# Reworked start-up and final phases: identity load, x-tile norm/transpose pipeline, conv PSUM order and a ten-slot output ring

A Trainium2 kernel in raw Bass for eight cores, reviewed for correctness before it was run.

## The reference

~~~python
import math
import jax, jax.numpy as jnp
from jax import lax
import numpy as np
D_MODEL = 1024
BATCH = 8
SEQ = 2048
DEPTH = 1
DEC_BATCH = 128
DEC_SEQ = 8
PAST_LEN = 16384
PAGE_SIZE = 128
RET_HEADS = 4
RET_DK = D_MODEL // RET_HEADS
RET_DV = D_MODEL // RET_HEADS
RET_WIDTH = RET_HEADS * RET_DV
RET_CHUNK = 128
ROPE_BASE = 10000.0
CONV_DIM = D_MODEL
CONV_WIDTH = 3
MEM_LEN = 256
MEM_HEADS = 4
MEM_HEAD_DIM = D_MODEL // MEM_HEADS
MEM_WIDTH = MEM_HEADS * MEM_HEAD_DIM
N_BRANCH = 3
EPS = 1e-6
IN_SIZES = (RET_HEADS * RET_DK, RET_HEADS * RET_DK, RET_WIDTH, RET_WIDTH,
            CONV_DIM, CONV_DIM, CONV_DIM, CONV_DIM,
            MEM_WIDTH, MEM_WIDTH, N_BRANCH * D_MODEL)
IN_TOTAL = sum(IN_SIZES)
kernel_name = 'hybrid_retention_shortconv_memxattn_step'
def rms_norm(x, g):
    xf = x.astype(jnp.float32)
    y = xf * lax.rsqrt(jnp.mean(xf * xf, axis=-1, keepdims=True) + EPS)
    return (y * g.astype(jnp.float32)).astype(x.dtype)
def rotary(x, pos):
    half = x.shape[-1] // 2
    inv = ROPE_BASE ** (-jnp.arange(half, dtype=jnp.float32) / half)
    ang = pos.astype(jnp.float32)[:, None] * inv[None, :]
    cos = jnp.cos(ang)[None, :, None, :]
    sin = jnp.sin(ang)[None, :, None, :]
    xf = x.astype(jnp.float32)
    x1, x2 = xf[..., :half], xf[..., half:]
    return jnp.concatenate([x1 * cos - x2 * sin, x1 * sin + x2 * cos], axis=-1)
def retention(q, k, v, state0):
    B, L, H, _ = q.shape
    C = RET_CHUNK if L % RET_CHUNK == 0 else L
    n = L // C
    lg = jnp.log1p(-jnp.exp2(-5.0 - jnp.arange(H, dtype=jnp.float32)))
    idx = jnp.arange(C, dtype=jnp.float32)
    diff = idx[:, None] - idx[None, :]
    inner = jnp.where(diff[None] >= 0, jnp.exp(lg[:, None, None] * jnp.maximum(diff, 0.0)[None]), 0.0)
    q_dec = jnp.exp(lg[None, :] * (idx[:, None] + 1.0))
    k_dec = jnp.exp(lg[None, :] * (C - 1.0 - idx[:, None]))
    chunk_dec = jnp.exp(lg * C)
    def to_chunks(t):
        return t.reshape(B, n, C, H, t.shape[-1]).transpose(1, 0, 2, 3, 4)
    def step(S, blk):
        qc, kc, vc = blk
        s = jnp.einsum('bihd,bjhd->bhij', qc, kc) * inner[None]
        o = (jnp.einsum('bhij,bjhe->bihe', s, vc)
             + jnp.einsum('bihd,bhde->bihe', qc, S) * q_dec[None, :, :, None])
        S = (S * chunk_dec[None, :, None, None]
             + jnp.einsum('bjhd,bjhe->bhde', kc * k_dec[None, :, :, None], vc))
        return S, o
    S, o = lax.scan(step, state0, (to_chunks(q), to_chunks(k), to_chunks(v)))
    o = o.transpose(1, 0, 2, 3, 4).reshape(B, L, H, v.shape[-1])
    return o, S
def memory_kv(mem, mem_norm_g, w_mem_kv):
    B = mem.shape[0]
    kv = rms_norm(mem, mem_norm_g) @ w_mem_kv
    k, v = jnp.split(kv, 2, axis=-1)
    return (k.reshape(B, MEM_LEN, MEM_HEADS, MEM_HEAD_DIM),
            v.reshape(B, MEM_LEN, MEM_HEADS, MEM_HEAD_DIM))
def mixer_layer(x, pos, ret_state, conv_state, mem_k, mem_v,
                norm_g, w_in, b_gate, ret_norm_g, conv_w, conv_b,
                w_ret_o, w_conv_o, w_mem_o, w_out):
    B, L, _ = x.shape
    h = rms_norm(x, norm_g)
    z = h @ w_in
    (rq, rk, rv, rg, cu, cb, cc, cg, mq, mg, gl) = jnp.split(
        z, [int(o) for o in np.cumsum(IN_SIZES)[:-1]], axis=-1)
    q = rotary(rq.reshape(B, L, RET_HEADS, RET_DK), pos)
    k = rotary(rk.reshape(B, L, RET_HEADS, RET_DK), pos) * (RET_DK ** -0.5)
    v = rv.reshape(B, L, RET_HEADS, RET_DV).astype(jnp.float32)
    o, new_ret = retention(q, k, v, ret_state.astype(jnp.float32))
    o = o * lax.rsqrt(jnp.mean(o * o, axis=-1, keepdims=True) + EPS) * ret_norm_g.astype(jnp.float32)
    o = o.reshape(B, L, RET_WIDTH).astype(x.dtype) * jax.nn.silu(rg)
    y_ret = o @ w_ret_o
    pre = cc * cu
    xp = jnp.concatenate([conv_state.astype(pre.dtype), pre], axis=1)
    conv = conv_b + sum(conv_w[t] * xp[:, t:t + L] for t in range(CONV_WIDTH))
    new_conv = xp[:, L:]
    y_conv = (cb * conv * jax.nn.silu(cg)) @ w_conv_o
    qm = mq.reshape(B, L, MEM_HEADS, MEM_HEAD_DIM).astype(jnp.float32)
    s = jnp.einsum('blhd,bmhd->bhlm', qm, mem_k.astype(jnp.float32)) * (MEM_HEAD_DIM ** -0.5)
    p = jax.nn.softmax(s, axis=-1)
    om = jnp.einsum('bhlm,bmhd->blhd', p, mem_v.astype(jnp.float32))
    om = om.reshape(B, L, MEM_WIDTH).astype(x.dtype) * jax.nn.silu(mg)
    y_mem = om @ w_mem_o
    g_ret, g_conv, g_mem = jnp.split(jax.nn.sigmoid(gl + b_gate), N_BRANCH, axis=-1)
    merged = g_ret * y_ret + g_conv * y_conv + g_mem * y_mem
    y = x + merged @ w_out
    return y, new_ret.astype(x.dtype), new_conv
def setup_inputs(seed: int = 0) -> dict:
    key = jax.random.key(seed)
    ks = jax.random.split(key, 24)
    f32 = jnp.float32
    nrm = lambda k, s, sc: jax.random.normal(k, s, f32) * sc
    return {
        'x_prompt': nrm(ks[0], (BATCH, SEQ, D_MODEL), 1.0),
        'x_sample': nrm(ks[1], (DEC_BATCH, DEC_SEQ, D_MODEL), 1.0),
        'state_ret': nrm(ks[2], (DEPTH, DEC_BATCH, RET_HEADS, RET_DK, RET_DV), 0.5),
        'state_conv': nrm(ks[3], (DEPTH, DEC_BATCH, CONV_WIDTH - 1, CONV_DIM), 1.0),
        'cache_mem_k': nrm(ks[4], (DEPTH, DEC_BATCH, MEM_LEN, MEM_HEADS, MEM_HEAD_DIM), 1.0),
        'cache_mem_v': nrm(ks[5], (DEPTH, DEC_BATCH, MEM_LEN, MEM_HEADS, MEM_HEAD_DIM), 1.0),
        'mem_prompt': nrm(ks[6], (BATCH, MEM_LEN, D_MODEL), 1.0),
        'norm_g': 1.0 + nrm(ks[7], (DEPTH, D_MODEL), 0.02),
        'w_in': nrm(ks[8], (DEPTH, D_MODEL, IN_TOTAL), D_MODEL ** -0.5),
        'b_gate': nrm(ks[9], (DEPTH, N_BRANCH * D_MODEL), 0.02),
        'ret_norm_g': 1.0 + nrm(ks[10], (DEPTH, RET_HEADS, RET_DV), 0.02),
        'conv_w': nrm(ks[11], (DEPTH, CONV_WIDTH, CONV_DIM), CONV_WIDTH ** -0.5),
        'conv_b': nrm(ks[12], (DEPTH, CONV_DIM), 0.02),
        'w_ret_o': nrm(ks[13], (DEPTH, RET_WIDTH, D_MODEL), RET_WIDTH ** -0.5),
        'w_conv_o': nrm(ks[14], (DEPTH, CONV_DIM, D_MODEL), CONV_DIM ** -0.5),
        'w_mem_o': nrm(ks[15], (DEPTH, MEM_WIDTH, D_MODEL), MEM_WIDTH ** -0.5),
        'w_out': nrm(ks[16], (DEPTH, D_MODEL, D_MODEL), D_MODEL ** -0.5),
        'mem_norm_g': 1.0 + nrm(ks[17], (DEPTH, D_MODEL), 0.02),
        'w_mem_kv': nrm(ks[18], (DEPTH, D_MODEL, 2 * MEM_WIDTH), D_MODEL ** -0.5),
        'final_norm_g': 1.0 + nrm(ks[19], (D_MODEL,), 0.02),
    }
def reference(x_prompt, x_sample, state_ret, state_conv, cache_mem_k, cache_mem_v, mem_prompt,
              norm_g, w_in, b_gate, ret_norm_g, conv_w, conv_b, w_ret_o, w_conv_o, w_mem_o,
              w_out, mem_norm_g, w_mem_kv, final_norm_g):
    Bp, Lp, _ = x_prompt.shape
    Ls = x_sample.shape[1]
    pos_p = jnp.arange(Lp, dtype=jnp.int32)
    pos_s = PAST_LEN + jnp.arange(Ls, dtype=jnp.int32)
    hp, hs = x_prompt, x_sample
    ret_p, ret_s, conv_p, conv_s, mk_list, mv_list = [], [], [], [], [], []
    for l in range(DEPTH):
        mk_p, mv_p = memory_kv(mem_prompt, mem_norm_g[l], w_mem_kv[l])
        zr = jnp.zeros((Bp, RET_HEADS, RET_DK, RET_DV), x_prompt.dtype)
        zc = jnp.zeros((Bp, CONV_WIDTH - 1, CONV_DIM), x_prompt.dtype)
        hp, rp, cp = mixer_layer(hp, pos_p, zr, zc, mk_p, mv_p,
                                 norm_g[l], w_in[l], b_gate[l], ret_norm_g[l], conv_w[l], conv_b[l],
                                 w_ret_o[l], w_conv_o[l], w_mem_o[l], w_out[l])
        hs, rs, cs = mixer_layer(hs, pos_s, state_ret[l], state_conv[l], cache_mem_k[l], cache_mem_v[l],
                                 norm_g[l], w_in[l], b_gate[l], ret_norm_g[l], conv_w[l], conv_b[l],
                                 w_ret_o[l], w_conv_o[l], w_mem_o[l], w_out[l])
        ret_p.append(rp); ret_s.append(rs); conv_p.append(cp); conv_s.append(cs)
        mk_list.append(mk_p); mv_list.append(mv_p)
    y_prompt = rms_norm(hp, final_norm_g)
    y_sample = rms_norm(hs, final_norm_g)
    new_ret_prompt = jnp.stack(ret_p)
    new_ret_sample = jnp.stack(ret_s)
    new_conv_prompt = jnp.stack(conv_p)
    new_conv_sample = jnp.stack(conv_s)
    new_mem_k_prompt = jnp.stack(mk_list)
    new_mem_v_prompt = jnp.stack(mv_list)
    return (y_prompt, y_sample, new_ret_prompt, new_ret_sample, new_conv_prompt, new_conv_sample,
            new_mem_k_prompt, new_mem_v_prompt)
~~~

## The kernel before

This version passed the check below.

Parts that the change does not touch are left out, as marked.

~~~python
import contextlib
import numpy as np
import concourse.bass as bass
import concourse.mybir as mybir
from concourse.bass_utils import run_bass_kernel_spmd
F32 = mybir.dt.float32
BF16 = mybir.dt.bfloat16
AF = mybir.ActivationFunctionType
ALU = mybir.AluOpType
AX = mybir.AxisListType
NCORES = 8
D = 1024
LP = 2048
NB = 16
LS = 8
NS = NB * LS
NT = LP + NS
NTILE = NT // 128
PAST = 16384
EPS = 1e-6
RC2 = 256
GROUPS = [(0, 512), (512, 512), (1024, 512), (1536, 512), (2048, 128)]
COMPUTE = ('pe', 'act', 'dve', 'pool')
ENGS = ('pe', 'act', 'dve', 'pool', 'sp')
# ... lines 25 to 31 left out
class Op:
    __slots__ = ('eng', 'idx', 'fn', 'waits', 'signal', 'sem', 'val', 'is_dma', 'signo', 'tag')
    def __init__(self, eng, idx, fn, is_dma):
        self.eng = eng
        self.idx = idx
# ... lines 37 to 51 left out
class Plan:
# ... lines 53 to 60 left out
    def _dep(self, ev, d, kind):
# ... lines 62 to 78 left out
        ev.waits.append(d)
    def op(self, eng, fn, reads=(), writes=(), dma_sem=None, is_out=False):
        reads = _flat(reads)
        writes = _flat(writes)
# ... lines 83 to 122 left out
    def emit(self, nc):
# ... lines 124 to 130 left out
        with contextlib.ExitStack() as es:
            esem = {e: es.enter_context(nc.semaphore('c_' + e)) for e in COMPUTE}
            dsem = {k: es.enter_context(nc.semaphore('d_%s' % (k,))) for k in self.dma_counts}
# ... lines 134 to 153 left out
def _consts():
    half = 128
    inv = (np.float32(10000.0) ** (-(np.arange(half, dtype=np.float32)) / np.float32(half))).astype(np.float32)
    pos = np.concatenate([np.arange(LP, dtype=np.float32),
                          np.tile(PAST + np.arange(LS, dtype=np.float32), NB)]).astype(np.float32)
# ... lines 159 to 223 left out
def build_nc(stop=99, dbg=0):
    consts, CDX, CDS = _consts()
    nc = bass.Bass("TRN2", target_bir_lowering=False)
    def din(name, shape):
        return nc.dram_tensor(name, list(shape), F32, kind="ExternalInput").ap()
    def dout(name, shape):
        return nc.dram_tensor(name, list(shape), F32, kind="ExternalOutput").ap()
# ... lines 231 to 245 left out
    P = Plan()
    with contextlib.ExitStack() as es:
        def sb(name, shape, dt=F32):
            return es.enter_context(nc.sbuf_tensor(name, list(shape), dt))
        def psb(name, shape, dt=F32):
            return es.enter_context(nc.psum_tensor(name, list(shape), dt))
# ... lines 252 to 258 left out
        NSLOT = 4
# ... lines 260 to 279 left out
        free_h = list(range(2))
        def falloc():
            return free_f.pop(0)
        def ffree(i):
            free_f.append(i)
        def halloc():
# ... lines 286 to 288 left out
        class Arena:
            def __init__(self, t, n, rs):
                self.t = t
                self.rs = rs
                self.bufs = [Buf('ar') for _ in range((n + rs - 1) // rs)]
            def view(self, off, size, parts=128):
                return self.t[0:parts, off:off + size], self.bufs[off // self.rs:(off + size - 1) // self.rs + 1]
        AF_N = 4096
        AH_N = 8192
# ... lines 298 to 305 left out
        stat_i = [0]
        def stat():
            i = stat_i[0] % 8
            stat_i[0] += 1
            return i
        B_st = [Buf('st%d' % i) for i in range(8)]
        stgt = sb("stgt", [128, D])
        stg = [stgt[:, i * 512:(i + 1) * 512] for i in range(2)]
        B_stg = [Buf('stg0'), Buf('stg1')]
        NTF = 4
        tf = [sb("tf%d" % i, [128, 512])[:] for i in range(NTF)]
        B_tf = [Buf('tf%d' % i) for i in range(NTF)]
        tf += [xbuf[1][:, 0:512], xbuf[1][:, 512:1024], xbuf[0][:, 0:512], xbuf[0][:, 512:1024],
               hb[0].bitcast(F32), hb[1].bitcast(F32)]
        B_tf += [B_x[1][0], B_x[1][1], B_x[0][0], B_x[0][1], B_hb[0], B_hb[1]]
        tf_i = [0]
        tf_n = [NTF]
# ... lines 323 to 326 left out
        NTH = 4
        th_ = [sb("th%d" % i, [128, 1024], BF16) for i in range(NTH)]
        B_th = [Buf('th%d' % i) for i in range(NTH)]
        th_i = [0]
        def tha():
            i = th_i[0] % NTH
            th_i[0] += 1
            return i
        def sl(g):
            return slice(GROUPS[g][0], GROUPS[g][0] + GROUPS[g][1])
        def ld(dst, src, sem, extra=()):
            P.op('sp', lambda e: e.dma_start(out=dst, in_=src), writes=[B_c] + list(extra), dma_sem=sem)
        P.op('pool', lambda e: e.memset(ones[:], 1.0), writes=[B_c])
        P.op('pool', lambda e: e.memset(mhalf[:], -0.5), writes=[B_c])
        P.op('pool', lambda e: e.memset(epsb[:], EPS), writes=[B_c])
        P.op('pool', lambda e: e.memset(epsb4[:], 4.0 * EPS), writes=[B_c])
        B_id = Buf('ident')
        P.op('pool', lambda e: e.dma_start(out=idb[:], in_=c_ident), writes=[B_id], dma_sem='c1')
        RC = [B_c]
        blocks = _wblocks()
        wstate = {'issued': 0, 'next': 0}
        def wissue(upto, after=()):
            while wstate['issued'] < min(upto, len(blocks)):
                i = wstate['issued']
                s = i % NSLOT
                P.op('pool', lambda e, i=i, s=s: e.dma_start(out=wsl[s][:].rearrange("p k n -> p (k n)"), in_=wb[i]),
                     reads=list(after), writes=[B_w[s]], dma_sem='w%d' % s)
                wstate['issued'] += 1
        def wget():
            i = wstate['next']
            wstate['next'] += 1
            assert i < wstate['done'] + NSLOT
            wissue(i + 1)
            s = i % NSLOT
            return wsl[s], B_w[s]
        def wdone():
            wstate['done'] += 1
            wissue(wstate['done'] + NSLOT)
        wstate['done'] = 0
        wissue(1)
        def mm(out, lhsT, rhs, start, stop, reads, wbuf):
            P.op('pe', lambda e: e.matmul(out, lhsT=lhsT, rhs=rhs, start=start, stop=stop), reads=reads, writes=[wbuf])
        def tr(out, in_, ident, reads, wbuf):
            P.op('pe', lambda e: e.transpose(out=out, in_=in_, identity=ident), reads=reads + [B_id], writes=[wbuf])
        def rstd_of(sumsq_ap, out_ap, n, bufs, pre=1.0):
            s = 1.0 / (pre * pre)
            P.op('act', lambda e: e.activation(out=out_ap, in_=sumsq_ap, func=AF.Sqrt, bias=epsb[:, 0:1], scale=s / n),
                 reads=bufs + RC, writes=bufs)
            P.op('dve', lambda e: e.reciprocal(out=out_ap, in_=out_ap), reads=bufs, writes=bufs)
        def norm_tile(src_ap, g_tile, gbuf, xi, nparts=128):
            st = stat()
            sa = ssb[:, st * 4:st * 4 + 1]
            sb_ = ssb[:, st * 4 + 1:st * 4 + 2]
# ... lines 380 to 382 left out
            P.op('dve', lambda e: e.scalar_tensor_tensor(out=hb[xi][:], in0=xbuf[xi][:], scalar=sb_, in1=g_tile[:],
                                                         op0=ALU.mult, op1=ALU.mult),
                 reads=[B_x[xi], B_st[st], gbuf], writes=[B_hb[xi]])
        def transpose8(xi, dst3, dbufs, dbufs2=None):
            hi = halloc()
            for k in range(8):
# ... lines 389 to 394 left out
        if stop < 2:
            P.disabled = True
        def xtile_src(t):
            return xp[t * 128:(t + 1) * 128, :] if t < 16 else xs
        P.tag = 'p2'
        NXR = 6
# ... lines 401 to 408 left out
        x0 = {'ld': 0, 'n': 0, 'm': 0, 't': 0}
        def x_load():
            t = x0['ld']
            if t < NTILE:
                x0['ld'] += 1
                P.op('sp', lambda e: e.dma_start(out=xr[t % 6], in_=xtile_src(t)), writes=[B_xr[t % 6]], dma_sem='x%d' % (t % 6))
        def x_sq():
            t = x0['n']
            x0['n'] += 1
            c = 32 + t
            sa = ssb[:, c:c + 1]
            P.op('act', lambda e: e.activation(out=hr[t % 5], in_=xr[t % 6], func=AF.Square, scale=1.0 / 32, accum_out=sa),
                 reads=[B_xr[t % 6]], writes=[B_hr[t % 5], B_xs[t]])
            P.op('pool', lambda e: e.tensor_scalar(out=sa, in0=sa, scalar1=EPS, scalar2=None, op0=ALU.add), reads=[B_xs[t]], writes=[B_xs[t]])
            P.op('pool', lambda e: e.tensor_tensor(out=sa, in0=sa, in1=mhalf[:, 0:1], op=ALU.pow), reads=[B_xs[t]] + RC, writes=[B_xs[t]])
        def x_mul():
            t = x0['m']
            x0['m'] += 1
            sa = ssb[:, 32 + t:33 + t]
            P.op('dve', lambda e: e.scalar_tensor_tensor(out=hr[t % 5], in0=xr[t % 6], scalar=sa, in1=gaux[:], op0=ALU.mult, op1=ALU.mult),
                 reads=[B_xr[t % 6], B_xs[t], B_gaux], writes=[B_hr[t % 5]])
            x_load()
        def x_tr():
            t = x0['t']
            x0['t'] += 1
            g = min(t // 4, 4)
            hi = halloc()
            for k in range(8):
                tr(psh[hi][:, k * 128:(k + 1) * 128], hr[t % 5][:, k * 128:(k + 1) * 128], idb[:], [B_hr[t % 5]], B_psh[hi])
            src3 = psh[hi][:].rearrange("p (k t) -> p k t", k=8)
            dst3 = hT[:, :, t * 128:(t + 1) * 128]
            P.op('dve', lambda e: e.tensor_copy(out=dst3[:, 0:5, :], in_=src3[:, 0:5, :]), reads=[B_psh[hi]], writes=[B_hTg[g][0]])
            P.op('act', lambda e: e.copy(out=dst3[:, 5:8, :], in_=src3[:, 5:8, :]), reads=[B_psh[hi]], writes=[B_hTg[g][1]])
            hfree(hi)
        B_xs = [Buf('xs') for _ in range(NTILE)]
        B_k = Buf('svec'); B_k2 = Buf('qdecS')
        wissue(1)
        x_load()
        P.op('sp', lambda e: e.dma_start(out=gaux[:], in_=norm_g.partition_broadcast(128)), writes=[B_gaux], dma_sem='gaux')
        x_load()
        P.op('sp', lambda e: e.dma_start(out=svec[:], in_=svec_in), writes=[B_k], dma_sem='c2')
        for t in range(2, 6):
            x_load()
        x_sq()
        x_sq()
        x_mul()
        x_sq()
        wissue(2)
        x_mul()
        x_tr()
        x_sq()
        x_mul()
        x_tr()
        x_mul()
        x_tr()
        x_tr()
        P.op('dve', lambda e: e.tensor_scalar(out=hbg[:], in0=bg, scalar1=0.5, scalar2=None, op0=ALU.mult),
             reads=[B_k], writes=[B_k])
        RC = RC + [B_k]
        RCq = RC + [B_k2]
        def project_items(bidx, first, hook=None):
            for j in range(4):
                W, BW = wget()
                for c2 in range(2):
                    fc = j * 2 + c2
                    for g in range(5):
                        P.tag = 'proj%d' % bidx
                        n = GROUPS[g][1]
                        fg = falloc()
                        for k in range(8):
                            mm(psf[fg][:, 0:n], W[:, k, 256 + c2 * 128:256 + (c2 + 1) * 128], hT[:, k, sl(g)], k == 0, k == 7,
                               [B_hT, BW], B_psf[fg])
                        fy = falloc()
                        for k in range(8):
                            mm(psf[fy][:, 0:n], W[:, k, c2 * 128:(c2 + 1) * 128], ob[:, k, sl(g)], k == 0, k == 7,
                               [B_ob[k][g], BW], B_psf[fy])
                        ti = tfa()
                        bcol = bidx * 8 + fc
                        P.op('act', lambda e, fg=fg, ti=ti, n=n, bcol=bcol: e.activation(
                            out=tf[ti][:, 0:n], in_=psf[fg][:, 0:n], func=AF.Tanh, bias=hbg[:, bcol:bcol + 1], scale=0.5),
                            reads=[B_psf[fg]] + RC, writes=[B_tf[ti]])
                        ffree(fg)
                        if first:
                            P.op('dve', lambda e, fy=fy, ti=ti, n=n, fc=fc, g=g: e.scalar_tensor_tensor(
                                out=mgd[:, fc, sl(g)], in0=tf[ti][:, 0:n], scalar=1.0, in1=psf[fy][:, 0:n],
                                op0=ALU.add, op1=ALU.mult),
                                reads=[B_tf[ti], B_psf[fy]], writes=[B_mg[fc][g]] + B_scr0)
                        else:
                            t2 = tfa()
                            P.op('dve', lambda e, fy=fy, ti=ti, t2=t2, n=n: e.scalar_tensor_tensor(
# ... lines 499 to 523 left out
        for i in range(2):
            _v, _b = arF.view(1280 + i * 768, 514); pre.append(_v); B_pre.append(_b)
        _v, BL_preS = arF.view(2816, 160); preS = _v.rearrange("p (b r) -> p b r", r=10)
        P.op('sp', lambda e: e.dma_start(out=scT.rearrange("p c r -> p (c r)"), in_=sconv), writes=BL_scT, dma_sem='sctm')
        memx = []; B_memx = []; memb = []; B_memb = []
        for i in range(2):
            _v, _b = arH.view(i * 2048, 2048); memx.append(_v.bitcast(F32)); B_memx.append(_b)
            _v, _b = arH.view(4096 + i * 1024, 1024); memb.append(_v); B_memb.append(_b)
        _v, BL_memT = arH.view(6144, 2048); memT = _v.rearrange("p (k m) -> p k m", k=8)
        def mem_norm(t):
            if t == 0:
                P.op('sp', lambda e: e.dma_start(out=gaux[:], in_=mem_norm_g.partition_broadcast(128)), writes=[B_gaux], dma_sem='gaux')
                for tt in range(2):
                    P.op('sp', lambda e, tt=tt: e.dma_start(out=memx[tt], in_=memp[tt * 128:(tt + 1) * 128, :]),
                         writes=B_memx[tt], dma_sem='mx%d' % tt)
                return
            t -= 1
            st = stat()
            sa = ssb[:, st * 4:st * 4 + 1]
            P.op('act', lambda e: e.activation(out=memb[t], in_=memx[t], func=AF.Square, accum_out=sa),
                 reads=B_memx[t], writes=B_memb[t] + [B_st[st]])
            P.op('dve', lambda e: e.tensor_scalar(out=sa, in0=sa, scalar1=1.0 / D, scalar2=EPS, op0=ALU.mult, op1=ALU.add),
                 reads=[B_st[st]], writes=[B_st[st]])
            P.op('pool', lambda e: e.tensor_tensor(out=sa, in0=sa, in1=mhalf[:, 0:1], op=ALU.pow), reads=[B_st[st]] + RC, writes=[B_st[st]])
            P.op('dve', lambda e: e.scalar_tensor_tensor(out=memb[t], in0=memx[t], scalar=sa, in1=gaux[:], op0=ALU.mult, op1=ALU.mult),
                 reads=B_memx[t] + [B_st[st], B_gaux], writes=B_memb[t])
            hi = halloc()
            for k in range(8):
                tr(psh[hi][:, k * 128:(k + 1) * 128], memb[t][:, k * 128:(k + 1) * 128], idb[:], B_memb[t], B_psh[hi])
            src3 = psh[hi][:].rearrange("p (k t) -> p k t", k=8)
            P.op('dve', lambda e: e.tensor_copy(out=memT[:, :, t * 128:(t + 1) * 128], in_=src3), reads=[B_psh[hi]], writes=BL_memT)
            hfree(hi)
        def conv_item(c, g, W, BW, pi, po, tr4=None, sq2=()):
            if True:
                P.tag = 'conv'
                n = GROUPS[g][1]
                fcu = falloc(); fcc = falloc(); fcb = falloc(); fcg = falloc()
                for (fx, off) in ((fcu, 0), (fcc, 256), (fcb, 128), (fcg, 384)):
                    if tr4:
                        tr4.pop()()
                    for k in range(8):
                        mm(psf[fx][:, 0:n], W[:, k, off:off + 128], hT[:, k, sl(g)], k == 0, k == 7, [B_hTg[g], BW], B_psf[fx])
                for fn in sq2:
                    fn()
                t_cu = tfa()
                P.op('act', lambda e, fcu=fcu, t_cu=t_cu, n=n: e.copy(out=tf[t_cu][:, 0:n], in_=psf[fcu][:, 0:n]),
                     reads=[B_psf[fcu]], writes=[B_tf[t_cu]])
                ffree(fcu)
                if g < 4:
                    pb, Bp = pre[pi], B_pre[pi]
                    if g == 0:
                        P.op('pool', lambda e, pb=pb: e.memset(pb[:, 0:2], 0.0), writes=Bp)
                    else:
                        P.op('pool', lambda e, pb=pb, po=po: e.tensor_copy(out=pb[:, 0:2], in_=pre[po][:, 512:514]),
                             reads=B_pre[po], writes=Bp)
                    cur = pb[:, 2:514]; m1 = pb[:, 1:513]; m2 = pb[:, 0:512]
                    def v3(a):
                        return a
                else:
                    pb, Bp = preS, BL_preS
                    P.op('pool', lambda e, c=c: e.tensor_copy(out=preS[:, :, 0:2],
                                                              in_=scT[:, c, :].rearrange("p (b r) -> p b r", r=2)),
                         reads=BL_scT, writes=Bp)
                    cur = pb[:, :, 2:10]; m1 = pb[:, :, 1:9]; m2 = pb[:, :, 0:8]
                    def v3(a):
                        return a.rearrange("p (b t) -> p b t", t=8)
                P.op('dve', lambda e, fcc=fcc, t_cu=t_cu, n=n, cur=cur, v3=v3: e.tensor_tensor(
                    out=cur, in0=v3(psf[fcc][:, 0:n]), in1=v3(tf[t_cu][:, 0:n]), op=ALU.mult),
                    reads=[B_psf[fcc], B_tf[t_cu]], writes=Bp)
                ffree(fcc)
                t_cv = tfa()
                P.op('act', lambda e, t_cv=t_cv, cur=cur, n=n, c=c, v3=v3: e.activation(
                    out=v3(tf[t_cv][:, 0:n]), in_=cur, func=AF.Identity, bias=cbias[:, c:c + 1], scale=cw[:, 2, c:c + 1]),
                    reads=Bp + RC, writes=[B_tf[t_cv]])
                P.op('dve', lambda e, t_cv=t_cv, m1=m1, n=n, c=c, v3=v3: e.scalar_tensor_tensor(
                    out=v3(tf[t_cv][:, 0:n]), in0=m1, scalar=cw[:, 1, c:c + 1], in1=v3(tf[t_cv][:, 0:n]),
                    op0=ALU.mult, op1=ALU.add), reads=Bp + [B_tf[t_cv]] + RC, writes=[B_tf[t_cv]])
                P.op('dve', lambda e, t_cv=t_cv, m2=m2, n=n, c=c, v3=v3: e.scalar_tensor_tensor(
                    out=v3(tf[t_cv][:, 0:n]), in0=m2, scalar=cw[:, 0, c:c + 1], in1=v3(tf[t_cv][:, 0:n]),
                    op0=ALU.mult, op1=ALU.add), reads=Bp + [B_tf[t_cv]] + RC, writes=[B_tf[t_cv]])
                t_th = tfa()
                P.op('act', lambda e, fcg=fcg, t_th=t_th, n=n: e.activation(
                    out=tf[t_th][:, 0:n], in_=psf[fcg][:, 0:n], func=AF.Silu),
                    reads=[B_psf[fcg]], writes=[B_tf[t_th]])
                ffree(fcg)
                P.op('dve', lambda e, fcb=fcb, t_cv=t_cv, n=n: e.tensor_tensor(
                    out=tf[t_cv][:, 0:n], in0=psf[fcb][:, 0:n], in1=tf[t_cv][:, 0:n], op=ALU.mult),
                    reads=[B_psf[fcb], B_tf[t_cv]], writes=[B_tf[t_cv]])
                ffree(fcb)
                P.op('pool', lambda e, t_cv=t_cv, t_th=t_th, n=n, c=c, g=g: e.tensor_tensor(
                    out=ob[:, c, sl(g)], in0=tf[t_cv][:, 0:n], in1=tf[t_th][:, 0:n], op=ALU.mult),
                    reads=[B_tf[t_cv], B_tf[t_th]], writes=[B_ob[c][g]])
                if g == 3:
                    P.op('pool', lambda e, c=c, pb=pb: e.tensor_copy(out=nct[:, c * 2:c * 2 + 2], in_=pb[:, 512:514]), reads=Bp, writes=BL_nct)
                if g == 4:
                    P.op('pool', lambda e, c=c: e.tensor_copy(out=nct[:, 16 + c * 32:16 + (c + 1) * 32].rearrange("p (b r) -> p b r", r=2),
                                                              in_=preS[:, :, 8:10]), reads=Bp, writes=BL_nct)
        W0, BW0 = wget()
        W1, BW1 = wget()
        def x_pair():
            x_sq()
            x_mul()
        for g in range(5):
            nx = 0 if g == 4 else (1 if g == 3 else 4)
            conv_item(0, g, W0, BW0, 0, 0, sq2=[x_pair] * min(nx, 2))
            for fn in [x_pair] * max(nx - 2, 0):
                fn()
            conv_item(1, g, W1, BW1, 1, 1, tr4=[x_tr] * nx)
            if g == 0:
                wissue(3)
            if g == 1:
                wissue(4)
                P.op('sp', lambda e: e.dma_start(out=qdecS[:].rearrange("p h i -> p (h i)"), in_=c_qdecS.rearrange("h i -> (h i)").partition_broadcast(128)),
                     writes=[B_k2], dma_sem='c3')
        wdone()
        wdone()
        for c in range(2, 8):
            W, BW = wget()
            if 3 <= c < 6:
                mem_norm(c - 3)
            for g in range(5):
                conv_item(c, g, W, BW, g % 2, 1 - g % 2)
            wdone()
        P.op('sp', lambda e: e.dma_start(out=ncp, in_=nct[:, 0:16]), reads=BL_nct, dma_sem='o_nc', is_out=True)
        P.op('sp', lambda e: e.dma_start(out=ncs, in_=nct[:, 16:272]), reads=BL_nct, dma_sem='o_nc', is_out=True)
        if stop < 4:
            P.disabled = True
        _v, BL_KT = arF.view(0, 1024); KT = _v.bitcast(BF16).rearrange("p (k m) -> p k m", k=8)
        _v, BL_Vp = arF.view(1024, 1024); Vp = _v.bitcast(BF16).rearrange("p (t d) -> p t d", t=2)
        _v, BL_gs = arF.view(2048, 256); gs = _v
        _v, BL_Ps = arF.view(2304, 128); Ps = _v.bitcast(BF16)
        _v, BL_os = arF.view(2560, 128); osb = _v.bitcast(BF16)
        P.op('pool', lambda e: e.memset(qms[:], 0.0), writes=[B_mx])
        P.op('pool', lambda e: e.memset(pms[:], 0.0), writes=[B_qx])
        kvr = []; kvf = []; B_kvr = []
        for i in range(4):
            _v, _b = arH.view(i * 2048, 2048)
            kvf.append(_v); B_kvr.append(_b)
        kvf.append(hbt[:]); B_kvr.append(B_hb)
        kvf.append(stgt[:].bitcast(BF16)); B_kvr.append(B_stg)
        kvr = [v.rearrange("p (j c m) -> p j c m", j=4, c=2) for v in kvf]
        NKV = len(kvf)
        kv_next = [0]
        def kv_fill(upto):
            while kv_next[0] < min(upto, 32):
                G = kv_next[0]
                kv_next[0] += 1
                hh, L = G // 8, G % 8
                src = (cmk if L < 4 else cmv)[hh, L % 4]
                ri = G % NKV
                P.op('pool', lambda e, ri=ri, src=src: e.dma_start(out=kvf[ri], in_=src), writes=B_kvr[ri], dma_sem='kv%d' % ri)
        def mem_kv(j):
            P.tag = 'p1'
            W, BW = wget()
            if j < 2:
                for cp in range(2):
                    fi = falloc()
                    for c2 in range(2):
                        c = cp * 2 + c2
                        for k in range(8):
                            mm(psf[fi][:, c2 * 256:c2 * 256 + 256], W[:, k, c * 128:(c + 1) * 128], memT[:, k, :],
                               k == 0, k == 7, BL_memT + [BW], B_psf[fi])
                    ch = j * 4 + cp * 2
                    P.op('dve', lambda e, fi=fi, ch=ch: e.tensor_copy(
                        out=KT[:, ch:ch + 2, :], in_=psf[fi][:].rearrange("p (c m) -> p c m", c=2)),
                        reads=[B_psf[fi]], writes=BL_KT)
                    P.op('act', lambda e, fi=fi, cp=cp: e.copy(out=stg[cp][:], in_=psf[fi][:]), reads=[B_psf[fi]], writes=[B_stg[cp]])
                    ffree(fi)
                    P.op('sp', lambda e, ch=ch, cp=cp: e.dma_start(
                        out=nmk[ch * 128:(ch + 2) * 128, :].rearrange("(c p) m -> p c m", p=128),
                        in_=stg[cp][:].rearrange("p (c m) -> p c m", c=2)), reads=[B_stg[cp]], dma_sem='o_stg%d' % cp, is_out=True)
            else:
                for t in range(2):
# ... lines 697 to 728 left out
        def proj_q(h, g):
            W, BW = mem_w(h)
# ... lines 731 to 739 left out
        def proj_g(h, g, ech):
            W, BW = mem_w(h)
# ... lines 742 to 751 left out
        def samp_proj(h):
            P.tag = 'mem_s'
            W, BW = mem_w(h)
# ... lines 755 to 770 left out
        def samp_quad(h, L):
            P.tag = 'mem_s'
            s = L % 4
            G = h * 8 + L
# ... lines 775 to 814 left out
        def scores(i, qi):
# ... lines 816 to 841 left out
            return pi
        def p_trans(pi):
            P.tag = 'mem'
            hi = halloc()
# ... lines 846 to 880 left out
        for i in range(16):
# ... lines 882 to 890 left out
            P.tag = 'mem'
            if not last:
                hn, gn = (i + 1) // 4, (i + 1) % 4
                qn = proj_q(hn, gn)
                gnx = [proj_g(hn, gn, 0)]
            else:
                projM = project_items(2, False)
                pull(projM, 2)
            pti = p_trans(pi)
            if not last:
                gnx.append(proj_g(hn, gn, 1))
                if gn == 3:
                    wdone()
                if g == 2:
                    samp_pt(h)
                pi = scores(i + 1, qn)
                gprev, gcur = gcur, gnx
            else:
                pull(projM, 1)
        samp_step(15)
        pv(15, pti, gcur)
        samp_fin(3)
        if stop < 6:
            P.disabled = True
        tf_n[0] = NTF
        B_pr = [[B_gaux], B_x[1], B_stg, B_hb]
        pr = [gaux[:], xbuf[1][:], stgt[:], hbt[:].bitcast(F32)]
        pr_next = [0]
        def s_load(upto):
            while pr_next[0] < min(upto, 32):
                n = pr_next[0]
                pr_next[0] += 1
                P.op('sp', lambda e, n=n: e.dma_start(out=pr[n % 4], in_=sret[n]), writes=B_pr[n % 4], dma_sem='ss%d' % (n % 4))
        pull(projM, 7)
        s_load(4)
        pull(projM, 26)
        _v, BL_S32 = arF.view(0, 512); S32 = _v
        csb = []; B_csb = []
        for i in range(2):
            _v, _b = arF.view(512 + i * 1024, 1024); csb.append(_v); B_csb.append(_b)
        _v, BL_kdm = arF.view(2560, 512); kdm = _v.bitcast(BF16).rearrange("p (r d) -> p r d", r=4)
        csS, BL_csS = arF.view(3072, 256)
        gsS, BL_gsS = arF.view(3328, 256)
        _v, BL_vtmS = arF.view(3584, 128); vtmS = _v.bitcast(BF16)
        _v, BL_onS = arF.view(3712, 128); onS = _v.bitcast(BF16)
        maskSf, BL_maskSf = arF.view(3840, 128)
        _v, BL_stmS = arF.view(3968, 64); stmS = _v.bitcast(BF16)
        rmd, BL_rmd = arF.view(4032, 16)
        kdecX, BL_kdecX = arF.view(4048, 8)
        maskX = pms[:].bitcast(F32)[:, 0:RC2]
        qdecX = pms[:].bitcast(F32)[:, RC2:2 * RC2]
        B_mq = B_qx
        P.op('sp', lambda e: e.dma_start(out=rmd, in_=c_rmd), writes=BL_rmd, dma_sem='hc')
        P.op('sp', lambda e: e.dma_start(out=kdecX, in_=c_kdecX), writes=BL_kdecX, dma_sem='hc')
        P.op('sp', lambda e: e.dma_start(out=csS[:, 0:128], in_=c_cos[:, LP:NT]), writes=BL_csS, dma_sem='csS')
        P.op('sp', lambda e: e.dma_start(out=csS[:, 128:256], in_=c_sin[:, LP:NT]), writes=BL_csS, dma_sem='csS')
        gsg1 = xbuf[0][:].rearrange("p (c e) -> p c e", c=4)
        B_gsg1 = B_x[0]
        _v, BL_Sqb = arH.view(0, 2048); Sqf = _v; Sqb = _v.rearrange("p (j c e) -> p j c e", j=4, c=2)
        Sbf = []; B_Sbf = []; stmX = []; B_stmX = []
# ... lines 951 to 970 left out
        def proj_rot(h, off, rs, n, cs, Bcs, lo, hi_, Bdst):
            WA, BWA, WB, BWB = ret_w(h)
# ... lines 973 to 987 left out
            P.op('pool', lambda e: e.tensor_tensor(out=hi_, in0=tf[a1][:, 0:n], in1=tf[a2][:, 0:n], op=ALU.add),
                 reads=[B_tf[a1], B_tf[a2]], writes=[Bdst])
        def prot(i, off):
            h, g = i // 4, i % 4
            d = tha()
# ... lines 993 to 995 left out
        def samp_a(h):
            P.tag = 'ret_s'
            WA, BWA, WB, BWB = ret_w(h)
# ... lines 999 to 1073 left out
        def samp_c(h):
            P.tag = 'ret_s'
            f = foS[0]
            rs_, Brs = rms_rows([psf[f][:, 0:256]], [B_psf[f]], 1, [onS], BL_onS)
            def fin():
                P.op('dve', lambda e: e.scalar_tensor_tensor(out=onS, in0=psf[f][:, 0:256], scalar=rs_, in1=gsS, op0=ALU.mult, op1=ALU.mult),
                     reads=[B_psf[f], Brs, BL_gsS], writes=BL_onS)
# ... lines 1081 to 1190 left out
        def o_norm(fo):
            ov = [psf[fo[c // 2]][:, (c % 2) * 256:(c % 2) * 256 + 256] for c in range(4)]
            rs_, Brs = rms_rows(ov, [B_psf[fo[c // 2]] for c in range(4)], 4, [onb1[:, c, :] for c in range(4)], B_onb1)
            def fin():
                for c in range(4):
                    P.op('dve', lambda e, c=c: e.scalar_tensor_tensor(
# ... lines 1197 to 1209 left out
        for i in range(16):
            h, g = i // 4, i % 4
            WA, BWA, WB, BWB = ret_w(h)
# ... lines 1213 to 1243 left out
            if i < 15:
                qn = prot(i + 1, 0)
            else:
                projR = project_items(0, False)
                pull(projR, 1)
# ... lines 1249 to 1261 left out
                fins.append(samp_c(h))
            if i < 15:
                qi = qn
        pull(projR, 1)
        for fn in fins:
            fn()
        pull(projR, 1)
        samp_d(3)
        P.tag = 'ret'
        tail(15)
        if stop < 8:
            P.disabled = True
        pull(projR, 99)
        if stop < 9:
            P.disabled = True
        tf_n[0] = NTF
        P.op('sp', lambda e: e.dma_start(out=gaux[:], in_=final_norm_g.partition_broadcast(128)), writes=[B_gaux], dma_sem='gaux')
        W0, BW0 = wget()
        W1, BW1 = wget()
        allmg = [B_mg[fc][g] for fc in range(8) for g in range(5)]
        P.tag = 'final'
        def xload(t):
            if t < NTILE:
                P.op('sp', lambda e, t=t: e.dma_start(out=xbuf[t % NXR][:], in_=xtile_src(t)), writes=[B_x[t % NXR]], dma_sem='x%d' % (t % NXR))
        for t in range(4):
            xload(t)
        for t in range(NTILE):
            xi = t % NXR
            xload(t + 4)
            g = min(t // 4, 4)
            fr = [falloc(), falloc()]
            for j, (W, BW) in enumerate(((W0, BW0), (W1, BW1))):
                for k in range(8):
                    mm(psf[fr[j]][:], mgd[:, k, t * 128:(t + 1) * 128], W[:, k, :], k == 0, k == 7, [B_mg[k][g], BW], B_psf[fr[j]])
            for j in range(2):
                P.op('dve', lambda e, j=j, xi=xi, f=fr[j]: e.scalar_tensor_tensor(
                    out=xbuf[xi][:, j * 512:(j + 1) * 512], in0=psf[f][:], scalar=0.5, in1=xbuf[xi][:, j * 512:(j + 1) * 512],
                    op0=ALU.mult, op1=ALU.add), reads=[B_psf[fr[j]], B_x[xi]], writes=[B_x[xi]])
                ffree(fr[j])
            st = stat()
            sa = ssb[:, st * 4:st * 4 + 1]; sb_ = ssb[:, st * 4 + 1:st * 4 + 2]
            P.op('act', lambda e, xi=xi, sa=sa: e.activation(out=hb[xi][:], in_=xbuf[xi][:], func=AF.Square, accum_out=sa),
                 reads=[B_x[xi]], writes=[B_hb[xi], B_st[st]])
            rstd_of(sa, sb_, D, [B_st[st]])
            P.op('dve', lambda e, xi=xi, sb_=sb_: e.scalar_tensor_tensor(
                out=xbuf[xi][:], in0=xbuf[xi][:], scalar=sb_, in1=gaux[:], op0=ALU.mult, op1=ALU.mult),
                reads=[B_x[xi], B_st[st], B_gaux], writes=[B_x[xi]])
            dst = yp[t * 128:(t + 1) * 128, :] if t < 16 else ys
            P.op('sp', lambda e, dst=dst, xi=xi: e.dma_start(out=dst, in_=xbuf[xi][:]), reads=[B_x[xi]],
                 dma_sem='o_x%d' % xi, is_out=True)
        P.emit(nc)
    return nc, consts
_CACHE = {}
def kernel(x_prompt, x_sample, state_ret, state_conv, cache_mem_k, cache_mem_v, mem_prompt,
           norm_g, w_in, b_gate, ret_norm_g, conv_w, conv_b, w_ret_o, w_conv_o, w_mem_o,
           w_out, mem_norm_g, w_mem_kv, final_norm_g):
    f = lambda a: np.ascontiguousarray(np.asarray(a, dtype=np.float32))
    if 'nc' not in _CACHE:
        _CACHE['nc'] = build_nc()
    nc, consts = _CACHE['nc']
    shared = {
        "norm_g": f(norm_g).reshape(D),
        "svecd": np.ascontiguousarray(np.concatenate([f(b_gate).reshape(24, 128), f(conv_b).reshape(8, 128),
                                                     f(ret_norm_g).reshape(8, 128), f(conv_w).reshape(24, 128)], 0).T),
        "mem_norm_g": f(mem_norm_g).reshape(D), "final_norm_g": f(final_norm_g).reshape(D),
        "wb": _pack_weights({"w_in": f(w_in).reshape(D, 13312), "w_ret_o": f(w_ret_o).reshape(D, D),
                             "w_conv_o": f(w_conv_o).reshape(D, D), "w_mem_o": f(w_mem_o).reshape(D, D),
                             "w_out": f(w_out).reshape(D, D), "w_mem_kv": f(w_mem_kv).reshape(D, 2048)}),
        "c_cos": consts['cos'], "c_sin": consts['sin'], "c_maskX": consts['maskX'], "c_qdecX": consts['qdecX'],
        "c_kdecX": consts['kdecX'], "c_maskSf": consts['maskSf'], "c_rmd": consts['rmd'], "c_qdecS": consts['qdecS'],
        "c_ident": consts['ident'],
    }
    xpr = f(x_prompt); xsa = f(x_sample); sr = f(state_ret); sc = f(state_conv)
# ... lines 1335 to 1348 left out
    R = res.results
# ... lines 1350 to 1361 left out
~~~

## The change

The change shortens the head and tail of the kernel. The identity now arrives as fp32 on the SP queue and VectorE casts it, leaving the Pool queue to the weights. The remaining x tiles are squared, scaled and transposed in fixed slots between conv matmul groups, and those groups take their PSUM tiles just before use. The final phase prefetches eight x tiles into the idle arenas before the last projection ends, and it delays each tile's normalisation by one tile so that VectorE does not wait on ScalarE.

~~~diff
--- before.py
+++ after.py
@@ -340,9 +340,8 @@
         P.op('pool', lambda e: e.memset(mhalf[:], -0.5), writes=[B_c])
         P.op('pool', lambda e: e.memset(epsb[:], EPS), writes=[B_c])
         P.op('pool', lambda e: e.memset(epsb4[:], 4.0 * EPS), writes=[B_c])
         B_id = Buf('ident')
-        P.op('pool', lambda e: e.dma_start(out=idb[:], in_=c_ident), writes=[B_id], dma_sem='c1')
         RC = [B_c]
         blocks = _wblocks()
         wstate = {'issued': 0, 'next': 0}
         def wissue(upto, after=()):
@@ -441,28 +440,35 @@
             P.op('act', lambda e: e.copy(out=dst3[:, 5:8, :], in_=src3[:, 5:8, :]), reads=[B_psh[hi]], writes=[B_hTg[g][1]])
             hfree(hi)
         B_xs = [Buf('xs') for _ in range(NTILE)]
         B_k = Buf('svec'); B_k2 = Buf('qdecS')
-        wissue(1)
         x_load()
+        idv = tf[5][:, 0:128]
+        P.op('sp', lambda e: e.dma_start(out=idv, in_=c_ident), writes=[B_tf[5]], dma_sem='c1')
         P.op('sp', lambda e: e.dma_start(out=gaux[:], in_=norm_g.partition_broadcast(128)), writes=[B_gaux], dma_sem='gaux')
         x_load()
+        x_load()
         P.op('sp', lambda e: e.dma_start(out=svec[:], in_=svec_in), writes=[B_k], dma_sem='c2')
-        for t in range(2, 6):
+        for t in range(3, 6):
             x_load()
+        P.op('dve', lambda e: e.tensor_copy(out=idb[:], in_=idv), reads=[B_tf[5]], writes=[B_id])
         x_sq()
         x_sq()
         x_mul()
         x_sq()
-        wissue(2)
-        x_mul()
-        x_tr()
-        x_sq()
-        x_mul()
+        wissue(1)
         x_tr()
         x_mul()
+        x_sq()
         x_tr()
+        x_mul()
+        x_sq()
+        wissue(2)
         x_tr()
+        x_mul()
+        x_sq()
+        x_tr()
+        x_mul()
         P.op('dve', lambda e: e.tensor_scalar(out=hbg[:], in0=bg, scalar1=0.5, scalar2=None, op0=ALU.mult),
              reads=[B_k], writes=[B_k])
         RC = RC + [B_k]
         RCq = RC + [B_k2]
@@ -552,20 +558,23 @@
                 tr(psh[hi][:, k * 128:(k + 1) * 128], memb[t][:, k * 128:(k + 1) * 128], idb[:], B_memb[t], B_psh[hi])
             src3 = psh[hi][:].rearrange("p (k t) -> p k t", k=8)
             P.op('dve', lambda e: e.tensor_copy(out=memT[:, :, t * 128:(t + 1) * 128], in_=src3), reads=[B_psh[hi]], writes=BL_memT)
             hfree(hi)
-        def conv_item(c, g, W, BW, pi, po, tr4=None, sq2=()):
+        def conv_item(c, g, W, BW, pi, po, slot=None):
             if True:
                 P.tag = 'conv'
                 n = GROUPS[g][1]
-                fcu = falloc(); fcc = falloc(); fcb = falloc(); fcg = falloc()
-                for (fx, off) in ((fcu, 0), (fcc, 256), (fcb, 128), (fcg, 384)):
-                    if tr4:
-                        tr4.pop()()
+                def grp(si, off):
+                    f = falloc()
+                    if slot:
+                        slot(si, 0)
                     for k in range(8):
-                        mm(psf[fx][:, 0:n], W[:, k, off:off + 128], hT[:, k, sl(g)], k == 0, k == 7, [B_hTg[g], BW], B_psf[fx])
-                for fn in sq2:
-                    fn()
+                        mm(psf[f][:, 0:n], W[:, k, off:off + 128], hT[:, k, sl(g)], k == 0, k == 7, [B_hTg[g], BW], B_psf[f])
+                    if slot:
+                        slot(si, 1)
+                    return f
+                fcu = grp(0, 0)
+                fcc = grp(1, 256)
                 t_cu = tfa()
                 P.op('act', lambda e, fcu=fcu, t_cu=t_cu, n=n: e.copy(out=tf[t_cu][:, 0:n], in_=psf[fcu][:, 0:n]),
                      reads=[B_psf[fcu]], writes=[B_tf[t_cu]])
                 ffree(fcu)
@@ -590,8 +599,9 @@
                 P.op('dve', lambda e, fcc=fcc, t_cu=t_cu, n=n, cur=cur, v3=v3: e.tensor_tensor(
                     out=cur, in0=v3(psf[fcc][:, 0:n]), in1=v3(tf[t_cu][:, 0:n]), op=ALU.mult),
                     reads=[B_psf[fcc], B_tf[t_cu]], writes=Bp)
                 ffree(fcc)
+                fcb = grp(2, 128)
                 t_cv = tfa()
                 P.op('act', lambda e, t_cv=t_cv, cur=cur, n=n, c=c, v3=v3: e.activation(
                     out=v3(tf[t_cv][:, 0:n]), in_=cur, func=AF.Identity, bias=cbias[:, c:c + 1], scale=cw[:, 2, c:c + 1]),
                     reads=Bp + RC, writes=[B_tf[t_cv]])
@@ -600,8 +610,9 @@
                     op0=ALU.mult, op1=ALU.add), reads=Bp + [B_tf[t_cv]] + RC, writes=[B_tf[t_cv]])
                 P.op('dve', lambda e, t_cv=t_cv, m2=m2, n=n, c=c, v3=v3: e.scalar_tensor_tensor(
                     out=v3(tf[t_cv][:, 0:n]), in0=m2, scalar=cw[:, 0, c:c + 1], in1=v3(tf[t_cv][:, 0:n]),
                     op0=ALU.mult, op1=ALU.add), reads=Bp + [B_tf[t_cv]] + RC, writes=[B_tf[t_cv]])
+                fcg = grp(3, 384)
                 t_th = tfa()
                 P.op('act', lambda e, fcg=fcg, t_th=t_th, n=n: e.activation(
                     out=tf[t_th][:, 0:n], in_=psf[fcg][:, 0:n], func=AF.Silu),
                     reads=[B_psf[fcg]], writes=[B_tf[t_th]])
@@ -619,17 +630,22 @@
                     P.op('pool', lambda e, c=c: e.tensor_copy(out=nct[:, 16 + c * 32:16 + (c + 1) * 32].rearrange("p (b r) -> p b r", r=2),
                                                               in_=preS[:, :, 8:10]), reads=Bp, writes=BL_nct)
         W0, BW0 = wget()
         W1, BW1 = wget()
-        def x_pair():
-            x_sq()
-            x_mul()
+        def x_slot(si, post):
+            if si % 2 == 0:
+                return
+            if not post:
+                if x0['t'] < NTILE and x0['t'] < x0['lim']:
+                    x_tr()
+            elif x0['m'] < NTILE:
+                x_mul()
+                if x0['n'] < NTILE:
+                    x_sq()
         for g in range(5):
-            nx = 0 if g == 4 else (1 if g == 3 else 4)
-            conv_item(0, g, W0, BW0, 0, 0, sq2=[x_pair] * min(nx, 2))
-            for fn in [x_pair] * max(nx - 2, 0):
-                fn()
-            conv_item(1, g, W1, BW1, 1, 1, tr4=[x_tr] * nx)
+            x0['lim'] = 4 * (g + 2)
+            conv_item(0, g, W0, BW0, 0, 0, slot=x_slot)
+            conv_item(1, g, W1, BW1, 1, 1, slot=x_slot)
             if g == 0:
                 wissue(3)
             if g == 1:
                 wissue(4)
@@ -658,9 +674,9 @@
         kvr = []; kvf = []; B_kvr = []
         for i in range(4):
             _v, _b = arH.view(i * 2048, 2048)
             kvf.append(_v); B_kvr.append(_b)
-        kvf.append(hbt[:]); B_kvr.append(B_hb)
+        kvf.append(hbt[:]); B_kvr.append(B_hb[:2])
         kvf.append(stgt[:].bitcast(BF16)); B_kvr.append(B_stg)
         kvr = [v.rearrange("p (j c m) -> p j c m", j=4, c=2) for v in kvf]
         NKV = len(kvf)
         kv_next = [0]
@@ -912,9 +928,9 @@
         samp_fin(3)
         if stop < 6:
             P.disabled = True
         tf_n[0] = NTF
-        B_pr = [[B_gaux], B_x[1], B_stg, B_hb]
+        B_pr = [[B_gaux], B_x[1], B_stg, B_hb[:2]]
         pr = [gaux[:], xbuf[1][:], stgt[:], hbt[:].bitcast(F32)]
         pr_next = [0]
         def s_load(upto):
             while pr_next[0] < min(upto, 32):
@@ -1270,46 +1286,64 @@
         P.tag = 'ret'
         tail(15)
         if stop < 8:
             P.disabled = True
+        NFX = 10
+        fx = []; B_fx = []
+        for i in range(4):
+            _v, _b = arF.view(i * 1024, 1024); fx.append(_v); B_fx.append(_b)
+        for i in range(4):
+            _v, _b = arH.view(i * 2048, 2048); fx.append(_v.bitcast(F32)); B_fx.append(_b)
+        fx += [xbuf[0][:], xbuf[1][:]]; B_fx += [B_x[0], B_x[1]]
+        def xload(t):
+            if t < NTILE:
+                P.op('sp', lambda e: e.dma_start(out=fx[t % NFX], in_=xtile_src(t)), writes=B_fx[t % NFX], dma_sem='f%d' % (t % NFX))
+        P.tag = 'final'
+        P.op('sp', lambda e: e.dma_start(out=gaux[:], in_=final_norm_g.partition_broadcast(128)), writes=[B_gaux], dma_sem='gaux')
+        for t in range(8):
+            xload(t)
         pull(projR, 99)
         if stop < 9:
             P.disabled = True
         tf_n[0] = NTF
-        P.op('sp', lambda e: e.dma_start(out=gaux[:], in_=final_norm_g.partition_broadcast(128)), writes=[B_gaux], dma_sem='gaux')
         W0, BW0 = wget()
         W1, BW1 = wget()
-        allmg = [B_mg[fc][g] for fc in range(8) for g in range(5)]
         P.tag = 'final'
-        def xload(t):
-            if t < NTILE:
-                P.op('sp', lambda e, t=t: e.dma_start(out=xbuf[t % NXR][:], in_=xtile_src(t)), writes=[B_x[t % NXR]], dma_sem='x%d' % (t % NXR))
-        for t in range(4):
-            xload(t)
+        def f_add(t):
+            v, B = fx[t % NFX], B_fx[t % NFX]
+            g = min(t // 4, 4)
+            st = stat()
+            for j, (W, BW) in enumerate(((W0, BW0), (W1, BW1))):
+                f = falloc()
+                for k in range(8):
+                    mm(psf[f][:], mgd[:, k, t * 128:(t + 1) * 128], W[:, k, :], k == 0, k == 7, [B_mg[k][g], BW], B_psf[f])
+                P.op('dve', lambda e, j=j, f=f: e.scalar_tensor_tensor(
+                    out=v[:, j * 512:(j + 1) * 512], in0=psf[f][:], scalar=0.5, in1=v[:, j * 512:(j + 1) * 512],
+                    op0=ALU.mult, op1=ALU.add), reads=[B_psf[f], B], writes=[B])
+                ffree(f)
+            sa = ssb[:, st * 4:st * 4 + 1]
+            hi = tha()
+            P.op('act', lambda e: e.activation(out=th_[hi][:], in_=v, func=AF.Square, accum_out=sa),
+                 reads=[B], writes=[B_th[hi], B_st[st]])
+            P.op('act', lambda e: e.activation(out=sa, in_=sa, func=AF.Sqrt, bias=epsb[:, 0:1], scale=1.0 / D),
+                 reads=[B_st[st]] + RC, writes=[B_st[st]])
+            def fin():
+                P.op('dve', lambda e: e.reciprocal(out=sa, in_=sa), reads=[B_st[st]], writes=[B_st[st]])
+                P.op('dve', lambda e: e.scalar_tensor_tensor(
+                    out=v, in0=v, scalar=sa, in1=gaux[:], op0=ALU.mult, op1=ALU.mult),
+                    reads=[B, B_st[st], B_gaux], writes=[B])
+                dst = yp[t * 128:(t + 1) * 128, :] if t < 16 else ys
+                P.op('sp', lambda e: e.dma_start(out=dst, in_=v), reads=[B],
+                     dma_sem='o_f%d' % (t % NFX), is_out=True)
+            return fin
+        fin = None
         for t in range(NTILE):
-            xi = t % NXR
-            xload(t + 4)
-            g = min(t // 4, 4)
-            fr = [falloc(), falloc()]
-            for j, (W, BW) in enumerate(((W0, BW0), (W1, BW1))):
-                for k in range(8):
-                    mm(psf[fr[j]][:], mgd[:, k, t * 128:(t + 1) * 128], W[:, k, :], k == 0, k == 7, [B_mg[k][g], BW], B_psf[fr[j]])
-            for j in range(2):
-                P.op('dve', lambda e, j=j, xi=xi, f=fr[j]: e.scalar_tensor_tensor(
-                    out=xbuf[xi][:, j * 512:(j + 1) * 512], in0=psf[f][:], scalar=0.5, in1=xbuf[xi][:, j * 512:(j + 1) * 512],
-                    op0=ALU.mult, op1=ALU.add), reads=[B_psf[fr[j]], B_x[xi]], writes=[B_x[xi]])
-                ffree(fr[j])
-            st = stat()
-            sa = ssb[:, st * 4:st * 4 + 1]; sb_ = ssb[:, st * 4 + 1:st * 4 + 2]
-            P.op('act', lambda e, xi=xi, sa=sa: e.activation(out=hb[xi][:], in_=xbuf[xi][:], func=AF.Square, accum_out=sa),
-                 reads=[B_x[xi]], writes=[B_hb[xi], B_st[st]])
-            rstd_of(sa, sb_, D, [B_st[st]])
-            P.op('dve', lambda e, xi=xi, sb_=sb_: e.scalar_tensor_tensor(
-                out=xbuf[xi][:], in0=xbuf[xi][:], scalar=sb_, in1=gaux[:], op0=ALU.mult, op1=ALU.mult),
-                reads=[B_x[xi], B_st[st], B_gaux], writes=[B_x[xi]])
-            dst = yp[t * 128:(t + 1) * 128, :] if t < 16 else ys
-            P.op('sp', lambda e, dst=dst, xi=xi: e.dma_start(out=dst, in_=xbuf[xi][:]), reads=[B_x[xi]],
-                 dma_sem='o_x%d' % xi, is_out=True)
+            nf = f_add(t)
+            if fin is not None:
+                fin()
+            fin = nf
+            xload(t + 8)
+        fin()
         P.emit(nc)
     return nc, consts
 _CACHE = {}
 def kernel(x_prompt, x_sample, state_ret, state_conv, cache_mem_k, cache_mem_v, mem_prompt,
~~~

## The check

The check is the build for the chip, then a run in the instruction-level simulator with its race detector on. The run must end, and the outputs must be finite and agree with the reference within bounds. The ways it can end:

A. it passes
B. a data race: two accesses to the same memory (SBUF, PSUM or DRAM) that nothing orders, a PSUM bank conflict among them
C. a semaphore race: a wait that different increments can meet, or an increment or clear that is not ordered with a wait and can change what the wait sees
D. deadlock or hang: instructions wait on each other for ever, whether the build finds the cycle, the simulator stops, or the run times out
E. NaN or inf turns up in an output or on the way
F. wrong values: finite, but they differ from the reference by more than the check allows
G. a read of memory that was never written or still holds another tile's data, or an access out of bounds
H. the build refuses the kernel: no space, an operand or instruction that the hardware rules do not allow, or a check of the builder such as low-precision accumulation
I. the chip stops the program with an error

## The review, before the run

**Identity staging.** This place looks most like a clobber. `idv = tf[5][:, 0:128]` is `xbuf[1][:, 512:640]`. It is written by SP, then `x_load` runs for tiles 1 to 5, and only then does DVE copy it to `idb`. If one of `xr[1..5]` were `xbuf[1]`, the identity would be lost. The definition of `xr` is not shown.

The sizes settle it indirectly. Six fp32 tiles and five bf16 tiles take 6·2048 + 5·1024 = 17408 bf16 columns. That is exactly `mgd`, 8·2176. The first projection also writes `[B_mg[fc][g]] + B_scr0`, as scratch inside `mgd` would require. So `xbuf[1]` is free here. The DVE copy reads `B_tf[5]` and writes `B_id`, and every `tr` reads `B_id`. Source and staging are both fp32, so the SP DMA needs no cast.

**x pipeline counts.**
- The head issues loads 0–5, sq 0–5, mul 0–4 and tr 0–3. Group 0 of `hT` is therefore written before `conv_item(0, 0, ...)`.
- Each g has four active slots (si 1 and 3, two items).
- g=0: tr 4–7, mul 5–8, sq 6–9.
- g=1: tr 8–11, mul 9–12, sq 10–13.
- g=2: tr 12–15, mul 13–16, sq 14–16.
- g=3: tr 16.
- Every tr(t) follows mul(t), every mul follows its sq, and every group is transposed one g before its use.
- `hr[n % 5]`: sq(n) follows tr(n−5); for example sq(5) comes after tr(0).
- `xr[t % 6]`: load m+6 is emitted inside mul(m), after the last reader of tile m.

**Conv PSUM order.** `grp` allocates one bank at a time. Frees still come as cu, cc, cg, cb, and the FIFO order after an item is the same as before. The transposes run before a group opens and use `psh`, not a `psf` bank. The lambdas bind the tile numbers as defaults.

**`B_hb[:2]`.** `hbt` holds 2048 bf16 columns, the size of a kv tile. These are `hb[0]` and `hb[1]`, so later entries of `B_hb` are not needed to cover it.

**Final ring.** `fx` has ten slots: four in `arF` (4·1024 = 4096), four in `arH` (4·2048 = 8192), and two in `xbuf`.
- Loads 0–7 touch arenas only and are emitted after `tail(15)`. The remaining projection items use `psf`, `tf`, `ob`, `hT`, `mgd` and weights.
- Loads 8 and 9, the ones into `xbuf`, come after `pull(projR, 99)`.
- In iteration t, `xload(t + 8)` reuses the slot of tile t−2, whose `fin()` was emitted in iteration t−1. The load therefore waits for that store.
- The early `gaux` load is ordered by `B_gaux`, which is also the Buf of `pr[0]`.

**Semaphores.** Each `f%d` and `o_f%d` belongs to one slot. A slot's second load follows its first store, which follows the first wait. Twenty names are added to a few dozen, against the 256 on the core, of which some are reserved.

**Deadlock.** All dependencies point backward in plan order, and each engine keeps plan order. The blocked SP prefetches hold nothing that earlier work needs.

**Numerics and closures.** Square with `accum_out`, then Sqrt with `scale=1.0 / D` and `epsb`, then reciprocal is the former formula in place. `f_add` and `xload` keep `t`, `v`, `sa` and `hi` as locals of each call. `j` and `f` are lambda defaults. The `th_` scratch is 1024 wide and tracked by `B_th`.

**Least trust.** The early prefetch into `arF` and `arH` is the weakest place. It overwrites retention buffers, so a retention read that omits its Buf would be a race. Most of those buffers are rewritten per head or need their load dependency listed, and every shown access lists its Buf.

Chances: A 0.86, B 0.04, C 0.01, D 0.01, E 0.005, F 0.045, G 0.01, H 0.015, I 0.005.

Forecast: A

## The result

The version passed the check. It also gave the right result on a Trainium2 chip.

## Which parts matter

Each of these was run through the same check:

- the change without its part at lines 344 to 452 (from `P.op('pool', lambda e: e.dma_start(out=idb[:], in_=c_ident), writes=[B`) of the kernel before: passed the check
- the change without its part at lines 1274 to 1311 (from `pull(projR, 99)`) of the kernel before: passed the check

## Why

The whole version passed, and so did two versions with a part left out. One put back the old identity load and x load order (lines 344 to 452). The other put back the old final phase (lines 1274 to 1311). The slot pipeline in the conv groups stayed in both runs and was never isolated.

**Identity staging.** SP writes `idv = tf[5][:, 0:128]`, DVE copies it with `reads=[B_tf[5]], writes=[B_id]`, and every `tr` reads `B_id`. `tf[5]` is the second half of `xbuf[1]`. Loads for tiles 1 to 5 are emitted between the identity DMA and the copy. If one of those `xr` tiles had lain on `xbuf[1]`, the copy would have taken x data, and every transpose would have been wrong (not run). The pass of the full version speaks against that, since all tiles go through `idb`. The fp32 staging also matters: `c_ident` is an fp32 input and `idb` serves bf16 transposes. The Trainium skill's page "DMA: Bandwidth & Descriptors" says that a casting DMA must come from GpSimd, so SP could not load `idb` directly.

**Head and slots fit together.** The new head ends with six squares, five multiplies and four transposes emitted. While tiles remain, each active slot then does one transpose before its matmuls and one multiply and one square after them. At the first slot these are tr 4, mul 5 and sq 6. Tile 4 was multiplied in the head, and tile 5 was squared there.

With the old sequence of squares, multiplies and transposes, all three counters would stand at four. The first slot would then transpose tile 4 before its square and multiply, and would multiply it before its square (not run). The left-out run at lines 344 to 452 does not test this, because that sequence starts at the `x_sq()` calls from line 452 on and its reordered tail lies below that range.

**Groups of `hT`.** With four active slots per g and `x0['lim'] = 4 * (g + 2)`, g=0 transposes tiles 4–7, g=1 tiles 8–11, g=2 tiles 12–15, and g=3 tile 16. Group 0 of `hT` is written in the head, and each later group is written one g before its conv matmuls read it. A square of tile n reuses `hr[n % 5]` after the transpose of tile n−5, for example sq 5 after tr 0.

**Conv PSUM order.** `grp` takes a `psf` tile and calls the transpose slot before its own matmuls. The transposes write `psh` and the groups write `psf`. Each `grp` emits its eight matmuls in a row, so no conv group is opened inside another one's `psf` tile.

**Final ring.** In trip t the order is `f_add(t)`, `fin` of tile t−1, then `xload(t + 8)`. With `NFX = 10` that load takes the slot of tile t−2, whose `fin` and store were emitted in trip t−1. With eight slots the load would take tile t's own slot before its `fin`, and the delayed multiply would normalise the wrong rows (not run). Nine slots would work only while `fin()` stays before `xload(t + 8)`.

**Early prefetch.** The eight loads before `pull(projR, 99)` use only `arF` and `arH`, and they name the arenas' own Bufs. The shown projection code uses `hT`, `ob`, `mgd`, `tf`, weights and PSUM. The two `xbuf` slots are loaded only in trips 0 and 1, after that pull.

**Not settled.** The definition of `xr` and the body of the dependency tracker are left out, so their part is inferred from the passing runs. No run isolates `B_hb[:2]`, and no timing is shown.

## On a chip

Nothing printed here says whether the simulator shows stale same-engine reads. In `fin` the DVE `reciprocal` writes `sa` and the next DVE instruction uses `sa` as its per-partition scalar. The Trainium skill's page "VectorE: DVE Perf Modes" measured this pattern, with a `tensor_reduce` as the writer, as stale on trn2 without a semaphore or an intervening DVE instruction. Both instructions name `B_st[st]`, but the planner code that would turn this into a wait is left out. The version did give the right result on a Trainium2 chip, though that report does not show which waits were emitted.

## The review in hindsight

The forecast was right. The step that decided it was the count "The head issues loads 0–5, sq 0–5, mul 0–4 and tr 0–3", carried on through each g. It shows that every slot transposes a tile that is already multiplied and multiplies one that is already squared. The load figure in that count is short: the five multiplies of the head also call `x_load`, which issues loads 6–10, as the review's own line on `xr[t % 6]` implies. The ring step also holds: "`xload(t + 8)` reuses the slot of tile t−2, whose `fin()` was emitted in iteration t−1."

One claim is stronger than its support: "The sizes settle it indirectly." That six x tiles and five bf16 tiles add up to the size of `mgd` makes the placement of `xr` likely, but equal sizes are not a definition. The passing run carries that point.

The review also checked the slots and the head as one account but did not say how tightly they are coupled: a head that left the three counters equal would have broken the first slot.

## What to carry to other kernels

When a pipeline is re-timed, write down what the prologue leaves emitted for each stage and check that the first steady-state trip starts from exactly those numbers. When a consumer is delayed by one trip, recount the ring: the slot being refilled must belong to a tile whose last use was already emitted, and the refill must also be ordered after that use. When a casting load is moved off GpSimd, check that source and destination dtypes match, because only GpSimd DMAs cast.
